# A change to a kernel

A Trainium2 kernel in Tile for eight cores. Each change is traced through the code before it is run; then its result is given, and at the end why.

## The inputs

From the reference program:

~~~python
D_MODEL = 1024
BATCH = 1
SEQ = 1024
DEPTH = 2
CTX_LEN = 256
GRID_W = 64
N_MIXERS = 2
EPS = 1e-6
FN_EXPAND = 2
FN_WIDTH = FN_EXPAND * D_MODEL
FN_GROUPS = 8
FN_GROUP_DIM = FN_WIDTH // FN_GROUPS
DN_HEADS = 8
DN_DK = 128
DN_DV = 256
DN_QK_WIDTH = DN_HEADS * DN_DK
DN_V_WIDTH = DN_HEADS * DN_DV
DN_QKV_WIDTH = 2 * DN_QK_WIDTH + DN_V_WIDTH
DN_PROJ_WIDTH = DN_QKV_WIDTH + DN_V_WIDTH + 4 * DN_HEADS
DN_CONV = 3
DN_CHUNK = 64
N_FOURIER_LAYERS = (DEPTH + 1) // 2
N_DELTA_LAYERS = DEPTH // 2
kernel_name = "hybrid_fourier_gdn_prefix_backbone"
_drawn_inputs = setup_float32
def setup_float32(seed: int = 0) -> dict:
    key = jax.random.key(0)
    ks = jax.random.split(key, 20)
    f32 = jnp.float32
    D = D_MODEL
    nrm = lambda k, shape, s: jax.random.normal(k, shape, f32) * s
    log_dt = jax.random.uniform(ks[15], (N_DELTA_LAYERS, 2, DN_HEADS), f32,
                                math.log(1e-3), math.log(1e-1))
    dt = jnp.exp(log_dt)
    return {
        "x": nrm(ks[0], (BATCH, SEQ, D), 1.0),
        "c": nrm(ks[1], (BATCH, D), 1.0),
        "ctx": nrm(ks[2], (BATCH, CTX_LEN, D), 1.0),
        "c_ctx": nrm(ks[3], (D,), 1.0),
        "mod_w": nrm(ks[4], (DEPTH, D, 3 * D), 0.5 * D ** -0.5),
        "mod_b": nrm(ks[5], (DEPTH, 3 * D), 0.01),
        "norm_g": 1.0 + nrm(ks[6], (DEPTH, D), 0.01),
        "final_g": 1.0 + nrm(ks[7], (D,), 0.01),
        "fn_w_in": nrm(ks[8], (N_FOURIER_LAYERS, D, 2 * FN_WIDTH), D ** -0.5),
        "fn_w_grp": nrm(ks[9], (N_FOURIER_LAYERS, FN_GROUPS, FN_GROUP_DIM, FN_GROUP_DIM), FN_GROUP_DIM ** -0.5),
        "fn_w_out": nrm(ks[10], (N_FOURIER_LAYERS, FN_WIDTH, D), FN_WIDTH ** -0.5),
        "dn_w_in": nrm(ks[11], (N_DELTA_LAYERS, D, DN_PROJ_WIDTH), D ** -0.5),
        "dn_conv": nrm(ks[12], (N_DELTA_LAYERS, DN_CONV, DN_CONV, DN_QKV_WIDTH), 1.0 / DN_CONV),
        "dn_a_log": jnp.log(jax.random.uniform(ks[13], (N_DELTA_LAYERS, 2, DN_HEADS), f32, 1.0, 16.0)),
        "dn_dt_bias": dt + jnp.log(-jnp.expm1(-dt)),
        "dn_norm_g": 1.0 + nrm(ks[14], (N_DELTA_LAYERS, DN_DV), 0.01),
        "dn_w_out": nrm(ks[16], (N_DELTA_LAYERS, DN_V_WIDTH, D), DN_V_WIDTH ** -0.5),
    }
def setup_float32(seed=0):
    import zlib
    import numpy as np
    out = dict(_drawn_inputs(seed))
    spreads = {}
    factors = {'ctx': 29.168,
     'c_ctx': 29.956,
     'mod_b': 5.865,
     'norm_g': 8.0,
     'final_g': 34.193,
     'dn_norm_g': 59.831}
    for name, (base, spread) in spreads.items():
        noise = np.random.default_rng([zlib.crc32(name.encode()), seed]).standard_normal(out[name].shape)
        drawn = base * np.exp(spread * noise) if base else spread * noise
        out[name] = __import__('jax').numpy.asarray(drawn.astype(out[name].dtype))
    for name, factor in factors.items():
        out[name] = (out[name] * factor).astype(out[name].dtype)
    return out
def setup_inputs():
    return {k: jnp.asarray(v).astype(jnp.bfloat16) for k, v in setup_float32(0).items()}
~~~

## The kernel

This version passes the check below. Parts that the changes do not touch are left out, as marked.

~~~python
import itertools
from contextlib import ExitStack
import ml_dtypes
import numpy as np
import concourse.bass as bass
from concourse.replica_groups import PhysicalAddress, get_dma_mask_from_physical, logical_to_physical_core_id
from concourse import mybir
from concourse.kernels.custom_comms.mesh import (
    tile_mesh_allgather_device as allgather,
    tile_mesh_alltoall_device as alltoall,
)
F32 = mybir.dt.float32
BF = mybir.dt.bfloat16
# ... lines 14 to 18 left out
EPS = 1e-6
# ... lines 20 to 28 left out
def constants():
# ... lines 30 to 37 left out
    cb = np.concatenate(
# ... lines 39 to 48 left out
    ev = 2 * np.pi * ((l * 2 * a) % 1024) / 1024
# ... lines 50 to 57 left out
class Evac:
    def __init__(self, scalar, vector):
        self.scalar, self.vector, self.a, self.d = scalar, vector, 0.0, 0.0
    def pick(self, n, eng):
        ca, cd = 190 + n / 1.2, 150 + n / 0.96
        if eng is None:
            eng = "a" if self.a + ca <= self.d + cd else "d"
# ... lines 65 to 69 left out
    def copy(self, out, in_, n, scale=None, eng=None):
        if self.pick(n, eng) == "a":
            if scale is None:
                self.scalar.copy(out, in_)
            else:
                self.scalar.activation(out, in_, AF.Copy, scale=scale)
        elif scale is None:
            self.vector.tensor_copy(out, in_)
        else:
            self.vector.tensor_scalar(out, in_, scale, None, op0=ALU.mult)
    def shift(self, out, in_, bias, n, eng=None):
        if self.pick(n, eng) == "a":
            self.scalar.activation(out, in_, AF.Identity, bias=bias)
        else:
            self.vector.tensor_scalar(out, in_, bias, None, op0=ALU.add)
class Tables:
# ... lines 86 to 90 left out
    def load(self, name):
        p = self.scalar.preload_act_table_set(name)
        for u in self.users:
            self.after(p.ins, u)
        self.cur, self.users = p.ins.name, []
    def act(self, *args, **kw):
        i = self.scalar.activation(*args, **kw)
        self.after(i.ins, self.cur)
        self.users.append(i.ins.name)
        return i
# ... lines 101 to 111 left out
def kernel(tc, ins, outs):
    nc = tc.nc
    pid = nc.sync.partition_id()
    P, T, V, S = nc.gpsimd, InOrder(tc, nc.tensor), InOrder(tc, nc.vector), InOrder(tc, nc.scalar)
    ev = Evac(S, V)
    tb = Tables(tc, S)
    load = nc.sync.dma_start
# ... lines 119 to 123 left out
    with ExitStack() as stack:
        cst = stack.enter_context(tc.sbuf_pool(name="cst", bufs=1))
        ps = stack.enter_context(tc.psum_pool(name="ps", bufs=8))
        def bank(dt=F32, tag="b"):
            return ps.tile([128, 512 if dt == F32 else 1024], dt, name=tag, tag=tag, bufs=4)
        cb = cst.tile([128, cb_np.shape[1]], BF, name="cb")
# ... lines 130 to 132 left out
        ident, ones = cb[:, 0:128], cb[:, 128:256]
# ... lines 134 to 136 left out
        eye32 = cb[:, 1026:1058]
# ... lines 138 to 153 left out
        p0 = l0.__enter__()
# ... lines 155 to 158 left out
        lnb = p0.tile([128, 160], F32, name="lnb")
        sq = p0.tile([128, 8, 160], BF, name="sq")
        xT = p0.tile([128, 8, 160], F32, name="xT")
        hT = p0.tile([128, 8, 160], F32, name="hT")
        vrow = p0.tile([128, 128], BF, name="vrow")
        xs = p0.tile([128, 2, 1024], BF, name="xs")
        load(out=cb[:, 0:128], in_=cb_d[:, 0:128])
        load(out=xs[:, 0, :], in_=ins["x"][0, bass.ds(pid * 128, 128), :])
        load(out=xs[0:32, 1, :], in_=ins["ctx"][0, bass.ds(pid * 32, 32), :])
        S.dma_start(out=vrow[0:8, :], in_=ins["c"][0].rearrange("(r p) -> r p", p=128))
        S.dma_start(out=vrow[8:16, :], in_=ins["c_ctx"][:].rearrange("(r p) -> r p", p=128))
        S.dma_start(out=vrow[16:32, :], in_=ins["norm_g"][:, :].rearrange("l (r p) -> (l r) p", p=128))
        S.dma_start(out=vrow[32:38, :], in_=ins["mod_b"][:, :].rearrange("l (r p) -> (l r) p", p=128))
        mw = [p0.tile([128, 8, 384], BF, name="mw")] * 2
        load(out=mw[0][:], in_=ins["mod_w"][0].rearrange("(k p) n -> p k n", p=128))
        w0 = p0.tile([128, 8, 2, 256], BF, name="w0")
        wi = ins["fn_w_in"][0].rearrange("(k p) n -> p k n", p=128)
        load(out=w0[:, :, 0, :], in_=wi[:, :, bass.ds(pid * 256, 256)])
        load(out=w0[:, :, 1, :], in_=wi[:, :, bass.ds(pid * 256 + 2048, 256)])
        dfc = p0.tile([128, 2, 2, 256], BF, name="dfc")
        wg = p0.tile([128, 2, 256], BF, name="wg")
        dft = p0.tile([128, 4, 2, 2, 256], BF, name="dft")
        def behind(d, first, why):
            for x in d:
                tc.add_manual_dep(x.ins, first.name, mybir.DependencyInfo(
                    mybir.DependencyClass.Sync, mybir.DependencyReason.DATA), reason=why)
        def more_loads(first):
            d = []
            d.append(load(out=dfc[:], in_=dfc_d[:, :, :, :]))
            d.append(load(out=wg[:], in_=ins["fn_w_grp"][0, 0].rearrange("(k p) n -> p k n", p=128)))
            d.append(load(out=cb[:, 128:], in_=cb_d[:, 128:]))
            d.append(load(out=dft[:].rearrange("p l a b c -> p l (a b c)"), in_=dft_d[:, :, :]))
            d.append(load(out=mw[1][:], in_=ins["mod_w"][1].rearrange("(k p) n -> p k n", p=128)))
            wo = ins["fn_w_out"][0].rearrange("(r m p) n -> p r m n", p=128, m=2)
            for mt in range(2):
                for q in range(2):
                    d.append(load(out=wo0[:, 4 * q:4 * q + 4, mt, :], in_=wo[:, 4 * q:4 * q + 4, mt, :]))
            d += [
                load(out=wab[:], in_=wd[:, :, 6144:6176]),
# ... lines 198 to 211 stand in the diff
            P.memset(wb[:], 0.0)
            P.tensor_copy(wb[:, 128:160], ident[0:32, 0:32])
            P.tensor_copy(wabf[:], wab[:])
# ... lines 215 to 221 stand in the diff
        wd = ins["dn_w_in"][0].rearrange("(k p) n -> p k n", p=128)
        cw = ins["dn_conv"][0].rearrange("a b n -> (a b) n")
        def late_loads(first):
            d = [
                load(out=mk[:], in_=mk_d[:, :, :, :]),
                load(out=ng[:], in_=ins["dn_norm_g"][0].partition_broadcast(128)),
                load(out=fg[:], in_=ins["final_g"][:].partition_broadcast(128)),
            ]
            behind(d, first, 'behind the exchange')
# ... lines 231 to 235 left out
        nT = [p0.tile([128, 8, 2, 160], BF, name=f"nT{j}") for j in range(4)]
# ... lines 237 to 239 left out
        def modulation(l):
# ... lines 241 to 245 left out
            V.tensor_tensor(ms[l][:].rearrange("p (t c) -> p t c", c=2), mb[:, 0:6].rearrange("p (t c) -> p t c", c=2),
                            vT[:, 32 + 3 * l:35 + 3 * l].unsqueeze(2).to_broadcast([128, 3, 2]), op=ALU.add)
        def modulation_in(l):
            m = moda[l][:].rearrange("p r (t c) -> p (r t) c", c=2)
            for cnd in range(2):
                V.scalar_tensor_tensor(scl[l][:, cnd, :], m[:, 8:16, cnd], 1.0, vT[:, 16 + 8 * l:24 + 8 * l],
                                       op0=ALU.add, op1=ALU.mult)
            return m
        ss = cst.tile([128, 8], F32, name="ss")
        f = p0.tile([128, 2, 1280], BF, name="f")
        junk = f
        xn = p0.tile([128, 2, 1024], BF, name="xn")
        with tc.collective(replica_groups=GROUPS, shared_outs=[t[:] for t in nT] + [moda[0][:]], sems=5) as cc:
            V.memset(ss[:], 1.0)
            S.activation(junk[:, 0, 0:512], xs[:, 0, 0:512], AF.Square, accum_out=ss[:, 0:1])
# ... lines 261 to 270 left out
            n0 = p0.tile([128, 8, 160], BF, name="n0")
            inc = []
            def send_n(j):
# ... lines 274 to 279 left out
                inc.append(cc.remote_dma_broadcast_einops(
                    nT[j][:].rearrange("p r k t -> p r (k t)"), n0[:, 2 * j:2 * j + 2, :].rearrange("p k t -> p (k t)"),
                    remote_sem=cc.sems[j], repeat="R p f -> S p R f"))
# ... lines 283 to 289 left out
            incm = cc.remote_dma_broadcast_einops(moda[0][:], ms[0][:], remote_sem=cc.sems[4], repeat="R p f -> S p R f")
# ... lines 291 to 347 left out
        for ct in range(2):
# ... lines 349 to 373 left out
        def dft_ctx(mt):
# ... lines 375 to 385 left out
            S.copy(qc[:, mt, :], cbk[:, 128:256])
            V.tensor_tensor(f[:, mt, 1024:1152], cbk[:, 0:128], qc[:, mt, :], op=ALU.subtract)
            V.tensor_tensor(f[:, mt, 1279:1152:-1], cbk[:, 1:128], qc[:, mt, 1:128], op=ALU.add)
            V.tensor_copy(f[:, mt, 1152:1153], altb[:, 1:2])
            V.tensor_copy(f[:, mt, 512:513], altb[:, 0:1])
            V.tensor_tensor(fz[mt][:, :, 128:160], f[:, mt, 1024:1280].rearrange("p (s t) -> p s t", s=8),
                            sz[:, mt, 1024:1280].rearrange("p (s t) -> p s t", s=8), op=ALU.mult)
        def dft_lat(mt):
            qb, pb = bank(), bank()
            for (dst, cs) in ((qb, 1), (pb, 0)):
                for par in range(2):
                    for lt in range(4):
                        T.matmul(dst[:, par * 256:(par + 1) * 256],
                                 lhsT=A[:, lt, par, cs * 256 + mt * 128:cs * 256 + (mt + 1) * 128],
                                 rhs=dft[:, lt, cs, par, :], start=lt == 0, stop=lt == 3)
            S.copy(qs[:, mt, :], qb[:])
# ... lines 402 to 404 left out
            V.tensor_tensor(f[:, mt, 1022:512:-2], pb[:, 1:256], qs[:, mt, 1:256], op=ALU.add)
            V.tensor_tensor(f[:, mt, 1023:512:-2], pb[:, 256:512], qs[:, mt, 256:512], op=ALU.add)
            for a in (0, 4):
                V.tensor_tensor(fz[mt][:, a:a + 4, 0:128], f[:, mt, 128 * a:128 * a + 512].rearrange("p (s t) -> p s t", t=128),
                                sz[:, mt, 128 * a:128 * a + 512].rearrange("p (s t) -> p s t", t=128), op=ALU.mult)
        modulation(1)
        allgather(tc, moda[1][:], ms[1][:], "R p f -> S p R f", replica_groups=GROUPS)
        with tc.collective(replica_groups=GROUPS, shared_outs=[fa[0][:], fa[1][:]], sems=2) as cc:
            incs = []
            for mt in range(2):
                dft_ctx(mt)
                dft_lat(mt)
                incs.append(cc.remote_dma_broadcast_einops(fa[mt][:], fz[mt][:], remote_sem=cc.sems[mt],
                                                           rearrange="R P S F -> S P R F"))
                if mt == 0:
                    z_job(2, 1)
                    z_job(0, 1)
# ... lines 422 to 436 stand in the diff
                        T.transpose(tp[:, 128:160], xs[0:32, 1, k * 128:(k + 1) * 128], ident[0:32, 0:32])
                        ev.copy(xT[:, k, :], tp[:, 0:160], 160, eng="a")
            for mt in range(2):
                cc.wait_inc(cc.sems[mt], incs[mt], acquire=[fa[mt][:]])
# ... lines 441 to 444 left out
        for mt in range(2):
            for k in ((4, 5, 6, 7, 0, 1, 2, 3), range(8))[mt]:
# ... lines 447 to 449 left out
                if mt:
                    for cnd, a, e in ((0, 0, 128), (1, 128, 160)):
                        V.scalar_tensor_tensor(hT[:, k, a:e], ob[k][:, a:e], m0[:, 16 + k, cnd:cnd + 1], xT[:, k, a:e],
                                               op0=ALU.mult, op1=ALU.add)
                    S.activation(sq[:, k, :], hT[:, k, :], AF.Square)
                    S.activation(hs[:, k, 0:128], hT[:, k, 0:128], AF.Copy, scale=scl[1][:, 0, k:k + 1])
                    V.tensor_scalar(hs[:, k, 128:160], hT[:, k, 128:160], scl[1][:, 1, k:k + 1], None, op0=ALU.mult)
        ssb = bank()
        T.strict = True
        for k in range(8):
            T.matmul(ssb[:, 0:160], lhsT=ones, rhs=sq[:, k, :], start=k == 0, stop=k == 7)
        bab = p0.tile([1, 64], F32, name="bab")
        bk = cst.tile([128, 6, 2], F32, name="bk")
# ... lines 463 to 468 left out
        rs_ins = nc.cur_bb.bb.instructions[-1].name
        b = bank(tag="f")
        for ct in range(6):
# ... lines 472 to 481 left out
        for h in range(2):
# ... lines 483 to 485 left out
            tb.after(S.copy(htok[:, h * 512:(h + 1) * 512], b[:]).ins, rs_ins)
# ... lines 487 to 495 left out
        held = V.tensor_copy(abs_[0:32, :, 4:8], b[0:32, 32:64].rearrange("p (x h) -> p h x", h=8)).ins.name
        bz = cst.tile([1, 256], BF, name="bz")
        b = bank(tag="f")
        for m in range(2):
            T.matmul(b[0:1, m * 128:(m + 1) * 128], lhsT=bk[:, 4 + m, 0:1], rhs=identf, start=True, stop=True)
        S.copy(bz[:], b[0:1, 0:256])
        T.strict = False
        l0.__exit__(None, None, None)
        p1 = stack.enter_context(tc.sbuf_pool(name="l1", bufs=1, reuse_waits="tile"))
        lm = tc.sbuf_pool(name="lm", bufs=1, reuse_waits="tile")
        pm = lm.__enter__()
        pa = stack.enter_context(tc.sbuf_pool(name="la", bufs=1, side="right", reuse_waits="tile"))
        lc = tc.sbuf_pool(name="lc", bufs=1, side="right", reuse_waits="tile")
        nA = [pa.tile([128, 8, 2, 160], BF, name=f"nA{j}") for j in range(4)]
        with tc.collective(replica_groups=GROUPS, shared_outs=[t[:] for t in nA] + [abr[:]], sems=5) as cc:
            def gather(j):
                return cc.remote_dma_broadcast_einops(
                    nA[j][:].rearrange("p r k t -> p r (k t)"), nsend[:, 2 * j:2 * j + 2, :].rearrange("p k t -> p (k t)"),
                    remote_sem=cc.sems[j], repeat="R p f -> S p R f")
            incs = [gather(0)]
            inca = cc.remote_dma_broadcast_einops(abr[:], abs_[:], remote_sem=cc.sems[4], rearrange="R P S F -> S P R F")
            incs += [gather(j) for j in range(1, 4)]
            trigger = nc.cur_bb.bb.instructions[-1]
            cc.wait_inc(cc.sems[0], incs[0], acquire=[nA[0][:]])
            cc.wait_inc(cc.sems[4], inca, acquire=[abr[:]])
            for j in range(1, 4):
                cc.wait_inc(cc.sems[j], incs[j], acquire=[nA[j][:]])
        late_loads(trigger)
        pc = lc.__enter__()
# ... lines 525 to 539 stand in the diff
        for i_ in (P.memset(xb[:], 0.0),
                   P.tensor_copy(Tn[:].rearrange("p a b c -> p (a b) c"), ident.unsqueeze(1).to_broadcast([128, 20, 128])),
                   P.tensor_copy(Tt[:].rearrange("p a b c -> p (a b) c"), ident.unsqueeze(1).to_broadcast([128, 20, 128]))):
            tb.after(i_.ins, trigger.name)
        def rhs_tok(k, blk):
            if blk < 2:
                return nA[k // 2][:, 4 * blk:4 * blk + 4, k % 2, 0:128]
            return nA[k // 2][:, :, k % 2, 128:160]
        def project_mm(b, ct, blk, k):
            T.matmul(b[:, 0:512 if blk < 2 else 256], lhsT=w1[:, k, ct * 128:(ct + 1) * 128], rhs=rhs_tok(k, blk),
# ... lines 550 to 580 stand in the diff
        def weave(main, fill, ratio):
            owed = 0.0
            for cost in main:
                owed += cost * ratio
                while owed > 0:
# ... lines 586 to 597 left out
        T.strict = True
# ... lines 599 to 615 left out
        for d in range(2):
            V.tensor_scalar(x4[:, d, :], ab[:, :, d], ea[:, 2 + d:3 + d], None, op0=ALU.add)
            V.tensor_scalar(x4[:, 2 + d, :], ab[:, :, 2 + d], -1.0, None, op0=ALU.mult)
        S.activation(sp[:], x4[:], AF.Abs)
        tb.act(sp[:], sp[:], AF.Exp, scale=-1.0)
        tb.act(sp[:], sp[:], AF.Ln, bias=1.0)
        V.scalar_tensor_tensor(sp[:], x4[:], 0.0, sp[:], op0=ALU.max, op1=ALU.add)
# ... lines 623 to 625 left out
        for d in range(2):
            V.tensor_scalar(gate[:, d, :], sp[:, d, :], ea[:, d:d + 1], -1.0, op0=ALU.mult, op1=ALU.mult)
        V.tensor_copy(ghl[:, 0, :, :], gate[:])
        V.tensor_tensor(ghl[:, 1, :, :], gate[:], ghl[:, 0, :, :], op=ALU.subtract)
        tb.act(beta[:], sp[:, 2:4, :], AF.Exp, scale=-1.0)
        ET = pm.tile([128, 2, 10, 128], BF, name="ET")
        groups = [(n0, n, d) for (n0, n) in ((0, 4), (4, 4), (8, 2)) for d in range(2)]
        chunk = [list(range(10)), [1, 0] + list(range(9, 1, -1))]
        def decay(gs):
            for (n0, n, d) in gs:
                b = bank(tag="f")
                o = b[:, 0:n * 128].rearrange("p (c i) -> p c i", c=n)
                T.matmul(o, lhsT=ident, rhs=neg[d].unsqueeze(1).to_broadcast([128, n, 128]), start=True, stop=False)
                for j in range(n):
                    c = chunk[d][n0 + j]
# ... lines 641 to 653 stand in the diff
        cum = bank(tag="f")
        for d in range(2):
            for j, m in enumerate((2 * d, 2 * d + 1, 4)):
                T.matmul(cum[:, (3 * d + j) * 10:(3 * d + j) * 10 + 10], lhsT=cf[:, m * 128:(m + 1) * 128], rhs=gate[:, d, :],
                         start=True, stop=True)
        cg = cst.tile([128, 2, 10], F32, name="cg")
        V.tensor_copy(cg[:], cum[:, 0:60].rearrange("p (d x c) -> p d x c", d=2, x=3)[:, :, 0, :])
        ex = cst.tile([128, 2, 3, 10], F32, name="ex")
        tb.act(ex[:].rearrange("p a b c -> p (a b c)"), cum[:, 0:60], AF.Exp)
        decay(groups[0:2])
# ... lines 664 to 669 stand in the diff
            for d in range(2):
                c = chunk[d][n_]
                P.tensor_scalar(dgx[:, d, n_, :], ident, ex[:, d, 2, c:c + 1], None, op0=ALU.mult)
# ... lines 673 to 688 stand in the diff
        where = [{c: n_ for n_, c in enumerate(chunk[d])} for d in range(2)]
        rk2 = cst.tile([128, 10], F32, name="rk2")
        ncc = cst.tile([128, 2, 10], F32, name="ncc")
        kcs = cst.tile([128, 2, 10], F32, name="kcs")
        def v_job(ct, blk, tag, eng):
            b = bank(tag=tag)
            for k in range(8):
                project_mm(b, ct, blk, k)
                if k == 3:
# ... lines 698 to 758 stand in the diff
        run(v_job(2, 2, "b", "d"))
        run(v_job(2, 0, "b", "d"))
        run(kconv)
        first = key_grams()
        def advance(n):
            for _ in range(n):
                next(first, None)
        advance(10)
        V.tensor_tensor(kcs[:], ncc[:], ex[:, :, 1, :], op=ALU.mult)
        y0 = cst.tile([128, 10], F32, name="y0")
        tn_ = cst.tile([128, 10], F32, name="tn_")
        def key_norms():
            I32 = mybir.dt.int32
            V.tensor_scalar(tn_[:].bitcast(I32), ssk[:, 0:10].bitcast(I32), 1, None, op0=ALU.arith_shift_right)
            V.tensor_scalar(y0[:].bitcast(I32), tn_[:].bitcast(I32), -1, 0x5F3759DF, op0=ALU.mult, op1=ALU.add)
            yield 0
            for _ in range(3):
                V.tensor_tensor(tn_[:], y0[:], y0[:], op=ALU.mult)
                yield 0
                V.tensor_tensor(tn_[:], tn_[:], ssk[:, 0:10], op=ALU.mult)
                yield 0
                V.tensor_scalar(tn_[:], tn_[:], -0.5, 1.5, op0=ALU.mult, op1=ALU.add)
                yield 0
                V.tensor_tensor(y0[:], y0[:], tn_[:], op=ALU.mult)
                yield 0
            V.scalar_tensor_tensor(nk[:], y0[:], -1.0, ssk[:, 0:10], op0=ALU.mult, op1=ALU.mult)
# ... lines 785 to 792 left out
        def solve_level(g, lv):
            n0, n, d = groups[g]
            tn, tt = Tn[:, d, n0:n0 + n, :], Tt[:, d, n0:n0 + n, :]
            x = xb[:, d, n0:n0 + n, :]
            b = bank()
            for j in range(n):
                rhs = sel1(ident, 0, d) if lv == 0 else sel1(Tn[:, d, n0 + j, :], lv, d)
                T.matmul(b[:, j * 64:(j + 1) * 64], lhsT=apk[:, d, n0 + j, 0, :], rhs=rhs, start=True, stop=True)
            if lv == 0:
                V.copy_predicated(sel(tn, 0, d), mask(d, 0, n), half(b, 0, n, 0))
                V.copy_predicated(sel(tt, 0, 1 - d), mask(1 - d, 0, n), sel(apk[:, d, n0:n0 + n, 0, :], 0, 1 - d))
                return
            S.copy(sel(x, lv, d), half(b, 0, n, lv))
            yield n * 35
            y = bank()
            for j in range(n):
                T.matmul(y[:, j * 64:(j + 1) * 64], lhsT=Tt[:, d, n0 + j, :], rhs=sel1(x[:, j, :], lv, d), start=True, stop=True)
            if lv < 6:
                for j in range(n):
                    T.matmul(y[:, 256 + j * 64:256 + (j + 1) * 64], lhsT=x[:, j, :], rhs=sel1(Tt[:, d, n0 + j, :], lv, 1 - d),
# ... lines 813 to 815 left out
            else:
                r, q = (64, 0) if d == 0 else (0, 64)
                ev.copy(tn[r:r + 64, :, q:q + 64], y[r:r + 64, 0:n * 64].rearrange("p (c i) -> p c i", c=n), n * 64)
            yield n * 70
        def solve(slots):
            for slot in slots:
                act = []
                for g in range(6):
                    lv = slot - 2 * (g // 2)
                    if 0 <= lv < 7:
                        act.append(solve_level(g, lv))
                while act:
                    live = []
                    for a in act:
                        if slot == 1:
                            advance(4)
                        c = next(a, None)
                        if c is not None:
# ... lines 834 to 852 stand in the diff
                for d in range(2):
                    c = chunk[d][n_]
# ... lines 855 to 870 stand in the diff
                b = bank(tag="f")
                for k in range(8):
                    T.matmul(b[:, 0:256], lhsT=nA[k // 2][:, r, k % 2, 0:128], rhs=w1[:, k, 512:768], start=k == 0, stop=False)
                    if k == 3:
                        yield 525
                T.matmul(b[:, 0:256], lhsT=ones[0:1, :], rhs=bz[0:1, :], start=False, stop=True)
                tb.act(zg[:, r, :], b[:, 0:256], AF.Silu)
                V.tensor_tensor(zg[:, r, :], zg[:, r, :], ng[:], op=ALU.mult)
                yield 600
        def gate_row():
            for h in range(2):
                b = bank(tag="f")
                for k in range(4):
                    T.matmul(b[:, k * 128:(k + 1) * 128], lhsT=m1[:, 16 + 4 * h + k, 0:1].to_broadcast([128, 128]), rhs=identf,
# ... lines 885 to 890 stand in the diff
            advance(99)
            v1 = itertools.chain(*(v_job(3, blk, "f", "a") for blk in (2, 0, 1)))
            z = gating((3, 4, 2, 5))
            small = itertools.chain(key_norms(), query_decay())
            def beside(g, skip, v, n):
                for i, cost in enumerate(g):
                    yield cost
                    next(small, None) if small_on[0] else None
                    if i >= skip and n:
                        yield next(v)
                        n -= 1
                for _ in range(n):
                    yield next(v)
# ... lines 904 to 918 stand in the diff
        left = list(fill)
        print("left", sum(left))
        run(fill)
        lc.__exit__(None, None, None)
        pb = stack.enter_context(tc.sbuf_pool(name="lb", bufs=1, side="right", reuse_waits="tile"))
# ... lines 924 to 930 stand in the diff
        sso = cst.tile([128, 8], F32, name="sso")
        so = cst.tile([128, 8], F32, name="so")
        fo = cst.tile([128, 8], F32, name="fo")
        bo = cst.tile([128, 8], F32, name="bo")
        V.tensor_scalar(bo[:], ssk[:, 12:20], 128 * EPS, None, op0=ALU.mult)
        oj = cst.tile([128, 256], BF, name="oj")
        yT = p1.tile([128, 8, 2, 128], BF, name="yT")
        def op_hg(n_):
            o = 0 if n_ >= 2 else 128
            b = bank(tag="f")
            for d in range(2):
                T.matmul(b[:, 256 * d + o:256 * d + 256], lhsT=Tn[:, d, n_, :],
                         rhs=apk[:, d, n_, 1 + o // 128:3, :].rearrange("p a b -> p (a b)"), start=True, stop=True)
            ev.copy(hg[:, :, n_, o:256], b[:].rearrange("p (d x) -> p d x", d=2)[:, :, o:256], 512 - 2 * o)
        def op_nm(n_):
            o = 0 if n_ >= 2 else 128
            b = bank(tag="f")
            for d in range(2):
                c = chunk[d][n_]
                T.matmul(b[:, 256 * d + o:256 * d + 256], lhsT=ek[:, d, n_, :], rhs=hg[:, d, n_, o:256], start=True, stop=False)
                if c >= 2:
                    T.matmul(b[:, 256 * d:256 * d + 128], lhsT=qtok[:, c - 2, :], rhs=dge[:, d, c - 2, :], start=False, stop=False)
                T.matmul(b[:, 256 * d + 128:256 * d + 256], lhsT=ident, rhs=dgx[:, d, n_, :], start=False, stop=True)
            ev.copy(nm[:, :, n_, o:256], b[:].rearrange("p (d x) -> p d x", d=2)[:, :, o:256], 512 - 2 * o)
        def op_state(n_, d):
            c = chunk[d][n_]
            b = bank()
            T.matmul(b[:, 0:256], lhsT=hg[:, d, n_, 128:256], rhs=vn[:, c, :], start=True, stop=n_ == 0)
            if n_:
                T.matmul(b[:, 0:256], lhsT=nm[:, d, n_, 128:256], rhs=st[:, d, n_ - 1, :], start=False, stop=True)
            ev.copy(st[:, d, n_, :], b[:, 0:256], 256, eng="a" if d else "d")
        ys = {}
        last_yt = [None]
        def op_out(r):
# ... lines 965 to 967 left out
            for d in range(2):
                n_ = where[d][c]
# ... lines 970 to 1022 left out
        pe = stack.enter_context(tc.sbuf_pool(name="le", bufs=1, reuse_waits="tile"))
# ... lines 1024 to 1029 left out
        for h in range(4):
            cs = slice(h * 256, (h + 1) * 256)
# ... lines 1032 to 1044 left out
        with tc.collective(replica_groups=GROUPS, shared_outs=[every[:]], sems=4) as cc:
            for h in range(4):
                cs = slice(h * 256, (h + 1) * 256)
# ... lines 1048 to 1051 left out
            for arm in tc.SwitchCoreId([mybir.EngineType.Pool], n=128):
# ... lines 1053 to 1057 left out
                for h in range(4):
                    cs = slice(h * 256, (h + 1) * 256)
                    cc.remote_dma(every[:, me, cs], fin[:, cs], remote_sem=cc.sems[h], pid=to.pnc, routing_id=to.rid,
                                  dma_engine_mask=mask[me])
                if me == 0:
                    for h in range(4):
                        cs = slice(h * 256, (h + 1) * 256)
                        cc.wait_inc(cc.sems[h], sum(m.bit_count() for m in mask), acquire=[every[:, :, cs]])
        for h in range(4):
            cs = slice(h * 256, (h + 1) * 256)
            nc.sync.dma_start(out=outs[0][0][:, cs].rearrange("(r p) n -> p r n", p=128), in_=every[:, :, cs])
~~~

## The check

Each version is built for the chip and then run in the instruction-level simulator with its race detector on. The run must end, and the outputs must be finite and agree with the reference within bounds. A version can fail by a data race, a semaphore race, a deadlock, NaN or inf, wrong values, a read of memory that it has not written, or a refusal by the build. The simulator fills memory that was never written with NaN and refuses most reads of bytes that still belong to an earlier tile. Tile gives a tile its slot at its first write; tiles of one tag take their slots in the order in which the code first writes them, while other ready work may be reordered; a deadlock over slots is found when the kernel is built.

## Change 1, to the kernel above

~~~diff
--- before.py
+++ after.py
@@ -198,14 +198,15 @@
                 load(out=al[:, 0:2], in_=ins["dn_a_log"][0, :, 0].partition_broadcast(128)),
                 load(out=al[:, 2:4], in_=ins["dn_dt_bias"][0, :, 0].partition_broadcast(128)),
                 load(out=crow[0:9, :], in_=cw[:, bass.ds(pid * 128 + 1024, 128)]),
-                load(out=crow[9:18, :], in_=cw[:, bass.ds(pid * 128, 128)]),
-                load(out=crow[18:27, :], in_=cw[:, bass.ds(pid * 256 + 2048, 128)]),
-                load(out=crow[27:36, :], in_=cw[:, bass.ds(pid * 256 + 2176, 128)]),
                 load(out=w1[:, :, 0:128], in_=wd[:, :, bass.ds(pid * 128 + 1024, 128)]),
                 load(out=w1[:, :, 128:256], in_=wd[:, :, bass.ds(pid * 128, 128)]),
                 load(out=w1[:, :, 256:512], in_=wd[:, :, bass.ds(pid * 256 + 2048, 256)]),
                 load(out=w1[:, :, 512:768], in_=wd[:, :, bass.ds(pid * 256 + 4096, 256)]),
             ]
+            for ct, col in enumerate((pid * 128, pid * 256 + 2048, pid * 256 + 2176)):
+                for j in range(4):
+                    d.append(load(out=crow2[12 * ct + 3 * j:12 * ct + 3 * j + 3, :].rearrange("y (x c) -> y x c", x=3),
+                                  in_=ins["dn_conv"][0][:, :, bass.ds(col + 32 * j, 32)]))
             behind(d, first, 'behind the gather')
             for n_, m in enumerate((512, 256, 640, 384, 128, 0)):
                 P.tensor_copy(cf[:, n_ * 128:(n_ + 1) * 128], cb[:, m:m + 128])
@@ -215,7 +216,8 @@
         w1 = cst.tile([128, 8, 768], BF, name="w1")
         wab = cst.tile([128, 8, 32], BF, name="wab")
         wabf = p0.tile([128, 8, 32], F32, name="wabf")
-        crow = p0.tile([36, 128], BF, name="crow")
+        crow = p0.tile([9, 128], BF, name="crow")
+        crow2 = p0.tile([36, 96], BF, name="crow2")
         al = cst.tile([128, 4], BF, name="al")
         ng = cst.tile([128, 256], BF, name="ng")
         fg = cst.tile([128, 1024], BF, name="fg")
@@ -422,15 +424,20 @@
                     z_job(1, 1)
                     tb.load(LOGEXP)
                     tapb = bank(BF, "f")
-                    T.transpose(tapb[:, 0:36], crow[:], ident[0:36, 0:36])
-                    taps = cst.tile([128, 36], F32, name="taps")
-                    V.tensor_copy(taps[:], tapb[:, 0:36])
-                    dg = cst.tile([128, 36, 32], BF, name="dg")
+                    T.transpose(tapb[:, 0:9], crow[:], ident[0:9, 0:9])
+                    T.transpose(tapb[0:96, 16:52], crow2[:], ident[0:36, 0:36])
+                    taps = cst.tile([128, 52], F32, name="taps")
+                    V.tensor_copy(taps[:, 0:9], tapb[:, 0:9])
+                    V.tensor_copy(taps[0:96, 16:52], tapb[0:96, 16:52])
+                    dg = cst.tile([128, 9, 128], BF, name="dg")
+                    sw = cst.tile([96, 36, 32], BF, name="sw")
+                    for i in range(9):
+                        V.tensor_scalar(dg[:, i, :], ident, taps[:, i:i + 1], None, op0=ALU.mult)
                     for i in range(36):
                         if i % 3 == 2:
-                            S.activation(dg[:, i, :], eye32, AF.Copy, scale=taps[:, i:i + 1])
+                            S.activation(sw[:, i, :], eye32[0:96, :], AF.Copy, scale=taps[0:96, 16 + i:17 + i])
                         else:
-                            V.tensor_scalar(dg[:, i, :], eye32, taps[:, i:i + 1], None, op0=ALU.mult)
+                            V.tensor_scalar(sw[:, i, :], eye32[0:96, :], taps[0:96, 16 + i:17 + i], None, op0=ALU.mult)
                     for k in range(8):
                         tp = bank(BF, "f")
                         T.transpose(tp[:, 0:128], xs[:, 0, k * 128:(k + 1) * 128], ident)
@@ -525,15 +532,17 @@
         ea = cst.tile([128, 4], F32, name="ea")
         V.tensor_copy(ea[:, 2:4], al[:, 2:4])
         tb.act(ea[:, 0:2], al[:, 0:2], AF.Exp)
-        pad = pc.tile([128, 2, 18, 66], BF, name="pad")
-        padc = pc.tile([128, 2, 258], BF, name="padc")
-        for r in (0, 17):
-            V.memset(pad[:, :, r, :], 0.0)
-        for c in (0, 65):
-            V.memset(pad[:, :, :, c], 0.0)
-        for c in (0, 257):
-            V.memset(padc[:, :, c], 0.0)
-        kq = pm.tile([128, 4, 4, 384], BF, name="kq")
+        pad = pc.tile([128, 2, 1446], BF, name="pad")
+        stk = pc.tile([96, 4, 1444], BF, name="stk")
+        plat = [pad[:, a, 0:1188].rearrange("p (r c) -> p r c", c=66) for a in range(2)]
+        for a in range(2):
+            for r in (0, 17):
+                V.memset(plat[a][:, r, :], 0.0)
+            for c in (0, 65):
+                V.memset(plat[a][:, :, c], 0.0)
+            for c in (1188, 1445):
+                V.memset(pad[:, a, c:c + 1], 0.0)
+        kq = pm.tile([128, 4, 1280], BF, name="kq")
         Tn = pm.tile([128, 2, 10, 128], BF, name="Tn")
         Tt = pm.tile([128, 2, 10, 128], BF, name="Tt")
         xb = pm.tile([128, 2, 10, 128], BF, name="xb")
@@ -550,31 +559,38 @@
                      start=k == 0, stop=k == 7)
         def project_out(b, ct, blk, eng):
             if blk < 2:
-                ev.shift(pad[:, ct % 2, 1 + 8 * blk:9 + 8 * blk, 1:65], b[:].rearrange("p (r c) -> p r c", c=64),
+                ev.shift(plat[ct % 2][:, 1 + 8 * blk:9 + 8 * blk, 1:65], b[:].rearrange("p (r c) -> p r c", c=64),
                          bk[:, ct, 0:1], 512, eng=eng)
             else:
-                ev.shift(padc[:, ct % 2, 1:257], b[:, 0:256], bk[:, ct, 1:2], 256, eng=eng)
-        def conv(ct, tag="f"):
-            bs = [bank(tag=tag) for _ in range(4)]
-            steps = [(tap, 0) for tap in range(9)] + [(3 + dx, 1) for dx in range(3) if ct != 1]
-            for tap, is_ctx in steps:
-                dy, dx = tap // 3, tap % 3
-                for i in range(4):
-                    for j in range(4):
-                        src, o = slice(32 * i, 32 * i + 32), slice(32 * j, 32 * j + 32)
-                        if is_ctx:
-                            T.matmul(bs[i][o, 256:384], lhsT=dg[src, ct * 9 + tap, :],
-                                     rhs=padc[src, ct % 2, 128 * (j % 2) + dx:128 * (j % 2) + dx + 128],
-                                     start=dx == 0, stop=dx == 2, tile_position=(32 * i, 32 * j))
-                        else:
-                            T.matmul(bs[i][o, 0:256], lhsT=dg[src, ct * 9 + tap, :],
-                                     rhs=pad[src, ct % 2, 4 * j + dy:4 * j + dy + 4, dx:dx + 64],
-                                     start=tap == 0, stop=tap == 8, tile_position=(32 * i, 32 * j))
-            n = 256 if ct == 1 else 384
-            yield 1300 if ct == 1 else 1500
-            for i in range(4):
-                tb.act(kq[:, ct, i, 0:n], bs[i][:, 0:n], AF.Silu)
-                yield 500
+                ev.shift(pad[:, ct % 2, 1189:1445], b[:, 0:256], bk[:, ct, 1:2], 256, eng=eng)
+        def stack3(ct):
+            for dx in range(3):
+                for j in range(4):
+                    load(out=stk[32 * dx:32 * dx + 32, j, :], in_=pad[32 * j:32 * j + 32, ct % 2, dx:dx + 1444])
+        def conv(ct):
+            bs = {blk: bank(tag="f") for blk in ((0, 1) if ct == 1 else (2, 0, 1))}
+            for blk, b in bs.items():
+                if ct == 0:
+                    for tap in range(9) if blk < 2 else range(3, 6):
+                        dy, dx = tap // 3, tap % 3
+                        rhs = plat[0][:, 8 * blk + dy:8 * blk + dy + 8, dx:dx + 64] if blk < 2 else pad[:, 0, 1188 + dx:1444 + dx]
+                        T.matmul(b[:, 0:512 if blk < 2 else 256], lhsT=dg[:, tap, :], rhs=rhs, start=tap == (0 if blk < 2 else 3),
+                                 stop=tap == (8 if blk < 2 else 5))
+                else:
+                    for dy in range(3) if blk < 2 else (1,):
+                        for j in range(4):
+                            if blk < 2:
+                                rhs = stk[:, j, (8 * blk + dy) * 66:(8 * blk + dy + 8) * 66].rearrange("p (r c) -> p r c", c=66)[:, :, 0:64]
+                            else:
+                                rhs = stk[:, j, 1188:1444]
+                            T.matmul(b[32 * j:32 * j + 32, 0:512 if blk < 2 else 256], lhsT=sw[:, 12 * (ct - 1) + 3 * j + dy, :],
+                                     rhs=rhs, start=dy == (0 if blk < 2 else 1), stop=dy == (2 if blk < 2 else 1),
+                                     tile_position=(0, 32 * j))
+            yield 1800 if ct == 1 else 2150
+            for blk, b in bs.items():
+                n, o = (512, 256 + 512 * blk) if blk < 2 else (256, 0)
+                tb.act(kq[:, ct, o:o + n], b[:, 0:n], AF.Silu)
+                yield 600
         def run(g):
             for _ in g:
                 pass
@@ -641,13 +657,13 @@
                     for hl in range(2):
                         T.matmul(b[:, j * 128:(j + 1) * 128], lhsT=ghl[:, hl, d, c:c + 1].to_broadcast([128, 128]), rhs=Rb[d],
                                  start=False, stop=hl == 1 and j == n - 1)
-                df = pc.tile([128, n, 128], F32, name="df", tag=f"df{n}", bufs=2)
+                df = pc.tile([128, 4, 128], F32, name="df", tag="df", bufs=2)
                 cs = cg[:, d, chunk[d][n0]:chunk[d][n0] + n] if chunk[d][n0 + 1] > chunk[d][n0] else None
                 for a, m in ([(0, n)] if cs is not None else [(0, 2), (2, 2)] if n0 == 0 else [(0, n)]):
                     c0 = chunk[d][n0 + a]
                     g = cg[:, d, c0:c0 + m] if d == 0 else (cg[:, d, c0:c0 - m:-1] if c0 >= m else cg[:, d, c0::-1])
                     V.tensor_tensor(df[:, a:a + m, :], o[:, a:a + m, :], g.unsqueeze(2).to_broadcast([128, m, 128]), op=ALU.subtract)
-                tb.act(ET[:, d, n0:n0 + n, :], df[:], AF.Exp)
+                tb.act(ET[:, d, n0:n0 + n, :], df[:, 0:n, :], AF.Exp)
         for piece in (1, 2):
             for j in kjobs + qjobs:
                 project_piece(j, piece)
@@ -664,6 +680,7 @@
         for j in kjobs + qjobs:
             project_piece(j, 3)
         decay(groups[2:])
+        stack3(1)
         dge = pm.tile([128, 2, 8, 128], BF, name="dge")
         dgx = pm.tile([128, 2, 10, 128], BF, name="dgx")
         for n_ in range(10):
@@ -673,16 +690,17 @@
                 if c >= 2:
                     P.tensor_scalar(dge[:, d, c - 2, :], ident, ex[:, d, 0, c:c + 1], None, op0=ALU.mult)
         tb.load(SILU)
-        kconv = conv(0, "f")
+        kconv = conv(0)
         next(kconv)
         T.strict = False
         first_conv = nc.cur_bb.bb.instructions[-1]
         ssk = cst.tile([128, 20], F32, name="ssk")
-        sq2 = pm.tile([128, 4, 384], BF, name="sq2")
+        sq2 = pm.tile([128, 1280], BF, name="sq2")
+        onec = cb[:, 128:129]
         apk = pm.tile([128, 2, 10, 3, 128], BF, name="apk")
         ek = pm.tile([128, 2, 10, 128], BF, name="ek")
         qtok = pm.tile([128, 8, 128], BF, name="qtok")
-        pg = pm.tile([128, 4, 256], BF, name="pg")
+        pg = pm.tile([128, 8, 128], BF, name="pg")
         tok = pm.tile([128, 10, 128], BF, name="tok")
         vn = p1.tile([128, 10, 256], BF, name="vn")
         zg = p1.tile([128, 8, 256], BF, name="zg")
@@ -698,61 +716,56 @@
                     yield 1050 if blk < 2 else 525
             project_out(b, ct, blk, eng)
             yield 1050 if blk < 2 else 525
-        def gram_mms(bs, ct):
-            for x in range(2 if ct else 3):
-                for i in range(4):
-                    for j in (range(4) if x < 2 else (0, 3)):
-                        r, t = slice(32 * j, 32 * j + 32), slice(128 * x, 128 * x + 128)
-                        T.matmul(bs[j][:, t], lhsT=kq[r, 0, i, t], rhs=kq[r, ct, i, t], start=i == 0, stop=i == 3,
-                                 tile_position=(32 * j, 0))
-        def norm_mms(bs, ct):
-            for x in range(2 if ct else 3):
-                for i in range(4):
-                    for j in (range(4) if x < 2 else (0, 3)):
-                        r, t = slice(32 * j, 32 * j + 32), slice(128 * x, 128 * x + 128)
-                        T.matmul(bs[j][:, 384 + x:385 + x], lhsT=sq2[r, i, t], rhs=ones[r, 0:1], start=i == 0, stop=i == 3,
-                                 tile_position=(32 * j, 0))
-            for j in range(4):
-                V.tensor_scalar(ssk[:, 10 * ct + 2 + 2 * j:10 * ct + 4 + 2 * j], bs[j][:, 384:386], EPS, None, op0=ALU.add)
+        def squares(ct, c0, c1):
+            V.tensor_tensor(sq2[:, c0 * 128:c1 * 128], kq[:, ct, c0 * 128:c1 * 128], kq[:, ct, c0 * 128:c1 * 128], op=ALU.mult)
+        def norms(ct, c0, tag):
+            b = bank(tag=tag)
+            for c in range(c0, 10):
+                T.matmul(b[:, c:c + 1], lhsT=sq2[:, c * 128:(c + 1) * 128], rhs=onec, start=True, stop=True)
+            V.tensor_scalar(ssk[:, 10 * ct + c0:10 * ct + 10], b[:, c0:10], EPS, None, op0=ALU.add)
+        def gram(b, i, ct, c):
+            T.matmul(b[:, i * 128:(i + 1) * 128], lhsT=kq[:, 0, c * 128:(c + 1) * 128], rhs=kq[:, ct, c * 128:(c + 1) * 128],
+                     start=True, stop=True)
         def key_grams():
-            for i in range(4):
-                V.tensor_tensor(sq2[:, i, :], kq[:, 0, i, :], kq[:, 0, i, :], op=ALU.mult)
-            bs = [bank(tag="f") for _ in range(4)]
-            gram_mms(bs, 0)
-            norm_mms(bs, 0)
-            run(v_job(2, 1, "b", "a"))
-            for c, j in ((0, 0), (1, 3)):
-                V.tensor_scalar(ssk[:, c:c + 1], bs[j][:, 386:387], EPS, None, op0=ALU.add)
+            for c0, c1 in ((0, 2), (2, 6), (6, 10)):
+                squares(0, c0, c1)
+            norms(0, 0, "b")
             V.reciprocal(rk2[:], ssk[:, 0:10])
             for d in range(2):
                 V.scalar_tensor_tensor(ncc[:, d, :], beta[:, d, :], -1.0, rk2[:], op0=ALU.mult, op1=ALU.mult)
-            for c, ds in ((0, (0, 1)), (2, (0,)), (3, (0,)), (1, (0, 1)), (9, (1,)), (8, (1,)), (2, (1,)), (3, (1,)), (4, (0,)),
-                          (5, (0,)), (6, (0, 1)), (7, (0, 1)), (5, (1,)), (4, (1,)), (8, (0,)), (9, (0,))):
-                b = bs[(c - 2) // 2][:, 128 * (c % 2):128 * (c % 2) + 128] if c >= 2 else bs[3 * c][:, 256:384]
+            at = {}
+            for cs in ((0, 1, 2, 3), (9, 8, 4, 5), (6, 7)):
+                b = bank(tag="f")
+                for i, c in enumerate(cs):
+                    gram(b, i, 0, c)
+                    at[c] = b[:, i * 128:(i + 1) * 128]
+            run(v_job(2, 1, "b", "a"))
+            for c, ds in ((0, (0, 1)), (1, (0, 1)), (2, (0,)), (3, (0,)), (9, (1,)), (8, (1,)), (2, (1,)), (3, (1,)), (4, (0,)),
+                          (5, (0,)), (7, (1,)), (6, (1,)), (5, (1,)), (4, (1,)), (6, (0,)), (7, (0,)), (8, (0,)), (9, (0,))):
                 for d in ds:
-                    V.scalar_tensor_tensor(apk[:, d, where[d][c], 0, :], b, ncc[:, d, c:c + 1], ET[:, d, where[d][c], :],
+                    V.scalar_tensor_tensor(apk[:, d, where[d][c], 0, :], at[c], ncc[:, d, c:c + 1], ET[:, d, where[d][c], :],
                                            op0=ALU.mult, op1=ALU.mult)
                     yield
         def query_grams():
-            bs = [bank(tag="f") for _ in range(4)]
-            gram_mms(bs, 1)
-            yield 800
-            for j in (0, 3, 1, 2):
-                S.copy(pg[:, j, :], bs[j][:, 0:256])
-                yield 400
+            for h in range(2):
+                b = bank(tag="f")
+                for i in range(4):
+                    gram(b, i, 1, 2 + 4 * h + i)
+                yield 300
+                S.copy(pg[:, 4 * h:4 * h + 4, :].rearrange("p a b -> p (a b)"), b[:])
+                yield 300
         def query_decay():
             for c in (2, 9, 3, 8, 4, 7, 5, 6):
                 for d in range(2):
-                    V.scalar_tensor_tensor(apk[:, d, where[d][c], 1, :], pg[:, (c - 2) // 2, 128 * (c % 2):128 * (c % 2) + 128],
-                                           ncc[:, d, c:c + 1], ET[:, d, where[d][c], :], op0=ALU.mult, op1=ALU.mult)
+                    V.scalar_tensor_tensor(apk[:, d, where[d][c], 1, :], pg[:, c - 2, :], ncc[:, d, c:c + 1],
+                                           ET[:, d, where[d][c], :], op0=ALU.mult, op1=ALU.mult)
                     yield 0
         def query_norms():
-            for i in range(4):
-                V.tensor_tensor(sq2[:, i, 0:256], kq[:, 1, i, 0:256], kq[:, 1, i, 0:256], op=ALU.mult)
-                yield 100
-            yield 300
-            norm_mms([bank(tag="f") for _ in range(4)], 1)
-            yield 100
+            for c in (2, 6):
+                squares(1, c, c + 4)
+                yield 200
+            norms(1, 2, "f")
+            yield 200
         nk = cst.tile([128, 10], F32, name="nk")
         for e in (T, V, S):
             e.strict = True
@@ -834,19 +847,14 @@
                             live.append(a)
                             yield c
                     act = live
-        parts = [(2, 0, range(0, 2)), (0, 2, range(2, 10, 2)), (1, 3, range(3, 10, 2))]
+        parts = [(0, 2), (2, 6), (6, 10)]
         def tokens(ct):
-            for x, c0, cs in parts[ct:]:
-                n = len(cs)
-                chs = slice(c0, c0 + 2 if n == 2 else 10, 1 if n == 2 else 2)
+            for c0, c1 in parts[ct:]:
                 b = bank(BF, "f")
-                for i in range(4):
-                    T.transpose(b[:, i * 128:(i + 1) * 128], kq[:, ct, i, 128 * x:128 * x + 128], ident)
-                view = b[:, 0:512].rearrange("p (i j c) -> p j i c", i=4, j=4)
-                if ct == 0:
-                    S.copy(tok[:, chs, :].rearrange("p j (i c) -> p j i c", i=4), view[:, 0:n, :, :])
-                else:
-                    S.copy(qtok[:, c0 - 2:8:2, :].rearrange("p j (i c) -> p j i c", i=4), view)
+                for c in range(c0, c1):
+                    T.transpose(b[:, (c - c0) * 128:(c - c0 + 1) * 128], kq[:, ct, c * 128:(c + 1) * 128], ident)
+                dst = tok[:, c0:c1, :] if ct == 0 else qtok[:, c0 - 2:c1 - 2, :]
+                S.copy(dst.rearrange("p a b -> p (a b)"), b[:, 0:128 * (c1 - c0)])
                 yield 264
         def scaled_keys():
             for n_ in range(10):
@@ -855,16 +863,16 @@
                     P.tensor_scalar(apk[:, d, n_, 2, :], tok[:, c, :], kcs[:, d, c:c + 1], None, op0=ALU.mult)
                     P.tensor_scalar(ek[:, d, n_, :], tok[:, c, :], ex[:, d, 0, c:c + 1], None, op0=ALU.mult)
         def value_tokens():
-            for x, c0, cs in parts:
+            for c0, c1 in parts:
                 b = bank(BF, "f")
-                for ct in range(2):
-                    for i in range(4):
-                        T.transpose(b[:, ct * 512 + i * 128:ct * 512 + (i + 1) * 128], kq[:, 2 + ct, i, 128 * x:128 * x + 128], ident)
-                    yield 264
-                view = b[:].rearrange("p (t j c) -> p t j c", t=8, j=4)
-                for j, c in enumerate(cs):
-                    out, in_ = vn[:, c, :].rearrange("p (t c) -> p t c", c=32), view[:, :, j, :]
-                    S.activation(out, in_, AF.Copy, scale=nk[:, c:c + 1])
+                for c in range(c0, c1):
+                    for j in range(2):
+                        o = (c - c0) * 256 + j * 128
+                        T.transpose(b[:, o:o + 128], kq[:, 2 + j, c * 128:(c + 1) * 128], ident)
+                    if c % 2:
+                        yield 264
+                for c in range(c0, c1):
+                    S.activation(vn[:, c, :], b[:, (c - c0) * 256:(c - c0 + 1) * 256], AF.Copy, scale=nk[:, c:c + 1])
                     yield 200
         def gating(rs):
             for r in rs:
@@ -885,6 +893,7 @@
                              start=True, stop=True)
                     yield 260
                 S.copy(gtr[:, h * 512:(h + 1) * 512], b[:])
+        last = [None]
         def early():
             yield from tokens(0)
             scaled_keys()
@@ -904,15 +913,18 @@
                     next(small, None) if small_on[0] else None
             small_on = [False]
             yield from beside(conv(1), 1, v1, 4)
-            yield from beside(query_grams(), 1, v1, 2)
+            stack3(2)
+            yield from beside(query_grams(), 0, v1, 2)
             small_on[0] = True
-            yield from beside(conv(2), 1, z, 3)
-            yield from beside(tokens(1), 0, z, 1)
-            yield from beside(conv(3), 1, z, 4)
-            yield from beside(gate_row(), 99, z, 0)
-            yield from value_tokens()
+            yield from beside(tokens(1), 0, z, 2)
+            yield from beside(conv(2), 1, z, 2)
+            stack3(3)
+            last[0] = nc.cur_bb.bb.instructions[-1]
+            yield from beside(gate_row(), 0, z, 4)
+            yield from conv(3)
             for _ in small:
                 pass
+            yield from value_tokens()
             yield from query_norms()
         fill = early()
         weave(solve(range(7)), fill, 2.7)
@@ -924,7 +936,7 @@
         wo1 = [pb.tile([128, 11, 1024], BF, name="wo1a"), p1.tile([128, 5, 1024], BF, name="wo1b")]
         wl = [load(out=wo1[1][:], in_=ins["dn_w_out"][0, 11 * 128:, :].rearrange("(k p) n -> p k n", p=128)),
               load(out=wo1[0][:], in_=ins["dn_w_out"][0, 0:11 * 128, :].rearrange("(k p) n -> p k n", p=128))]
-        behind(wl, first_conv, "behind the gather")
+        behind(wl, last[0], "behind the exchanges")
         hg = p1.tile([128, 2, 10, 256], BF, name="hg")
         nm = p1.tile([128, 2, 10, 256], BF, name="nm")
         st = p1.tile([128, 2, 10, 256], BF, name="st")
~~~

### Trace

1. The hunks, in order.
 - Loads: `crow` shrinks to nine key rows. Twelve loads fill `crow2[36, 96]` from `dn_conv`.
 - Taps: two transposes go into `tapb`. `taps` becomes [128, 52], `dg` becomes [128, 9, 128], and `sw` [96, 36, 32] is new.
 - Padding: `pad` becomes [128, 2, 1446] with the context inside it. `stk` [96, 4, 1444] is new, and `kq` becomes [128, 4, 1280].
 - `project_out`, `stack3` and `conv`: DMA copies and 96-row matmuls, three "f" banks per conv or two for queries.
 - `df`: one tag with two buffers. `stack3(1)` follows the second `decay`.
 - Squares, norms, grams, `pg`, tokens and values are re-indexed by chunk.
 - `early` is reordered, and `last[0]` orders the `wo1` loads.

2. Do the taps reach the right place? Row `12*ct + 3*j + y`, column `x*32 + c` of `crow2` holds tap (y, x) of channel 32j+c. The first load fills rows 0..2 and the last (ct=2, j=3) rows 33..35. The transpose puts x*32+c on the partition and 12ct+3j+y on the column, from column 16 of `tapb`. `sw[:, 16+i - 16]` takes `taps[0:96, 16+i]`, and conv reads `12*(ct-1)+3*j+dy`. These agree. The key transpose has 9 columns, an odd count. The Trainium skill's PSUM page says the half-word after the last element is zeroed. That is column 9, which nobody reads. The second transpose starts at the even column 16 and has 36 columns.

3. Are the new matmuls legal? `lhsT=sw[...]` is [96, 32], `rhs` has 96 partitions, and the output is partitions 32j..32j+31, so the column position 32j matches the output start and row 0 matches the operand start. For j=0..3 the four outputs share one bank in different quadrants. `start` on dy=0 clears bits only in the written quadrant, as the PSUM page has it, so interleaving j inside dy destroys no partial sum. The row position is always 0, so no two row tiles meet in one bank. N is 512 or 256, within a bank.

4. Do the indices of the shifted copies fit? `stk[32dx.., j, p]` equals `pad[32j.., ct%2, p+dx]`. With dx=2 the source ends at 1446, exactly the tile. For blk=1, dy=2 the slice is 660..1188, and row r, column c reads pad position r*66+c+dx, which is the intended neighbour. The context read `1188:1444` gives pad 1188+dx onward, with zeros at 1188 and 1445. The arithmetic holds.

5. Who writes what `stack3` reads? The memsets cover rows 0 and 17, columns 0 and 65, and elements 1188 and 1445 of each half. `project_out` with blk<2 fills the interior of `plat`. Elements 1189..1444 of half `ct % 2` come only from `ev.shift(pad[:, ct % 2, 1189:1445], ...)` with blk=2.
 - For ct=2, `v_job(2, 2)`, `v_job(2, 0)` and `v_job(2, 1)` all precede `stack3(2)`. Closed.
 - For ct=3, `v1` covers blocks 2, 0, 1 and gives six yields. Four are consumed beside `conv(1)` and two beside `query_grams`, and the sixth comes after the last `project_out`. `stack3(3)` follows. Closed.
 - For ct=1, `stack3(1)` runs after `project_piece(j, 3)` and `decay(groups[2:])`. It copies `pad[32j:32j+32, 1, dx:dx+1444]`, so the dx=0 copy already takes 1189..1443. A blk=2 projection for ct=1 would have to be in `qjobs`, whose definition is left out.

6. Is there a printed sign of a query context projection? The old conv says `for dx in range(3) if ct != 1`, the new one uses `(0, 1) if ct == 1`, and `tokens(1)` and `query_norms` skip chunks 0 and 1. Nothing consumes query context. The first printed writer of `pad[:, 1, 1189:1445]` is `v_job(3, 2, "f", "a")` inside `early`, after `stack3(1)`. The passing code never read `padc[:, 1]` for ct=1, so no write was needed before. On the printed lines, twelve DMAs read 256 context columns that no one has written in this tile. `pc` is opened after `l0` closes with `reuse_waits="tile"`, so the bytes are either fresh or an earlier tile's. The copied values are never used by conv(1), since it takes only `stk` positions below 1188; the fault would be the read itself.

7. Does `stk` survive its single buffer? `stack3(2)` is written after conv(1) has issued its matmuls, and `stack3(3)` after conv(2) has. Tile orders each write behind the reads, and `v_job(3)` writes to `pad[1]` behind the DMA reads. Closed.

8. Could the banks deadlock? `key_grams` holds three "f" banks instead of four, leaving one for `tokens(0)`. `advance(10)` performs 0d0, 0d1, 1d0, 1d1, 2d0, 3d0, 9d1, 8d1, 2d1, 3d1. This is what groups 0 and 1 need: chunks 0..3 for d=0, and 1, 0, 9, 8 for d=1. Slot 1 has two active groups and three rounds, so up to 24 advances finish the remaining ten before slot 2. conv(2) holds three "f" banks, and `gating` takes the fourth after the first Silu. No cycle shows.

9. Do the chunk layouts agree? `kq` places context at 0..255 and latents at 256+512*blk, so chunk c sits at 128c. The last value part, chunks 6..9, fills 4*256 = 1024 bf16 elements, one bank. `vn` keeps its channel order, j*128 + channel. `pg[:, c - 2, :]` matches the grams for 2+4h+i. `ssk[:, 12:20]` is filled by `norms(1, 2, "f")`. `small` is exhausted before `value_tokens` reads `nk`. `z` gives 8 yields and is asked for 2+2+4.

10. What of space and the last dependency? `stk` adds 11552 bytes and `sw` 2304. `kq` returns 2048, `df` 2048 and `sq2` 512. The total cannot be formed from the printed lines. `last[0]` is set once `fill` has been run, before `behind(wl, ...)`.

11. Weighing: indices, banks and orders close. The riskiest access is `stack3(1)`, copying context columns that the printed code writes only later. The forecast is a refused read of unwritten bytes, qualified by the left-out `qjobs` and by the values being discarded.

Verdict before the run: it reads memory that it has not written, or goes out of bounds (chance of passing: 42 in 100).

### Result

The version read memory that it had not written, or went out of bounds.

~~~text
concourse.bass_interp.WorkerFailure: Worker process crashed during simulation: 1 (exit code 1), 2 (exit code 1), 3 (exit code 1), 4 (exit code 1), 5 (exit code 1), 7 (exit code 1), 8 (exit code 1)
Worker 1 raised RuntimeError: Attempt to read data for sbuf tensor pad_1098 (id: 82) accessed memory that's potentially conflicting with
- ws1_292 (line 303, id: 58)
(The other workers' errors are in this exception's `raised`, and on stderr.)
~~~

## Trying a fix

Steps 5 and 6 found this fault: `stack3(1)` reads `pad[:, 1, 1189:1445]` unwritten. The message names `pad_1098`, whose bytes still conflict with `ws1_292` (id 58). A repair must write that gap before the copy; the border memset does so for both halves.

~~~diff
--- before.py
+++ after.py
@@ -541,6 +541,5 @@
             for c in (0, 65):
                 V.memset(plat[a][:, :, c], 0.0)
-            for c in (1188, 1445):
-                V.memset(pad[:, a, c:c + 1], 0.0)
+            V.memset(pad[:, a, 1188:1446], 0.0)
         kq = pm.tile([128, 4, 1280], BF, name="kq")
         Tn = pm.tile([128, 2, 10, 128], BF, name="Tn")
~~~

The memset covers 1188 to 1445 in both halves, so every element of `pad` is written before `stack3(1)`. The later context shifts overwrite 1189 to 1444 and leave the zero borders. No tile grows, and the extra ordering follows code order. The remaining risk is a fault that the early crash hid: bank slots around `conv(1)`, or values in the stacked convolution. The traced indices and bank counts closed, so a pass is likelier than not. Chance of passing: 77 in 100.

The patched version passed the check.

The run confirms that filling the gap before `stack3(1)` ends the refused read; it was not run on a chip. The patch cures the fault and keeps the whole change. It does more than needed: half 0's context needs no zeros, since its own projection is needed before it is read. The forecast's "every element of `pad` is written" rests, for the latent elements of half 1, on left-out lines. The try's "A repair must write that gap before the copy" is too strict: `conv(1)` needs only elements 0 to 1185 of each row of `stk`, so a `stack3(1)` that copied only those would not read the gap either.

## Why change 1 failed

The rule that bytes of an earlier tile may not be read comes from the check's description and the message. It applies to every SBUF byte that a plain DMA copy reads, whether or not its value is used later. Before the change nothing copied context for queries: `padc` was a separate tile, and `for dx in range(3) if ct != 1` kept the query conv from reading its half 1, which was read only for ct=3.

On a chip, not run, the code shows no harm from the stale values: `conv(1)` reads `stk` only up to 17*66 + 63 = 1185, and `stack3(2)` rewrites it before `conv(2)` reads it. Only the checker objects.

The trace in hindsight. The forecast was right, by the real cause. Steps 5 and 6 decided it. Step 6 says "twelve DMAs read 256 context columns"; the four dx=0 copies stop at 1443 and take 255 unwritten ones, 1189 to 1443, while the other eight take 256. Step 6 also rested on the left-out `qjobs`; the result and the pass after the memset make it likely that no query context projection stands there. Step 8 says the ten advances are what groups 0 and 1 need; those groups need eight of them, and 2d1 and 3d1 belong to group 5, which does no harm. Step 8's bank order and step 10's space, which could not be summed, are settled only so far as the patched version passes with the same tiles and the same order of banks.

To carry over. When separate padded buffers are merged and copied whole by DMA, check for each caller that every copied element has been written by then, including parts whose values that caller never uses.
